# A change to a kernel

A Trainium2 kernel in raw Bass. Each change is traced through the code before it is run; then its result is given, and at the end why.

## The inputs

From the reference program:

~~~python
D_MODEL = 2048
BATCH = 1
SEQ = 256
DEPTH = 2
CHUNK = 64
Q_BLOCK = 128
N_A = DEPTH // 2
N_B = DEPTH - N_A
RWKV_HEAD = 64
RWKV_HEADS = D_MODEL // RWKV_HEAD
DECAY_LORA = max(32, int(round(1.8 * D_MODEL ** 0.5 / 32)) * 32)
AAA_LORA = max(32, int(round(1.8 * D_MODEL ** 0.5 / 32)) * 32)
GN_EPS = 64e-5
DIFF_HEADS = D_MODEL // 256
DIFF_HEAD_DIM = D_MODEL // DIFF_HEADS // 2
SUBLN_EPS = 1e-5
DEEPNORM_ALPHA = (2.0 * DEPTH) ** 0.25
DEEPNORM_BETA = (8.0 * DEPTH) ** -0.25
LN_EPS = 1e-5
DEPTH_2 = 1
N_META = 16
POOL_WIDTH = D_MODEL // 2
POOL_WINDOWS = (2, 4, 8, 16)
N_POOL_GROUPS = len(POOL_WINDOWS)
POOL_GROUP_DIM = POOL_WIDTH // N_POOL_GROUPS
CONV_WIDTH = D_MODEL // 2
CONV_KERNEL = 31
D_FF = 4 * D_MODEL
IN_COLS = POOL_WIDTH + 2 * CONV_WIDTH + 2 * D_MODEL
RMS_EPS = 1e-6
_drawn_inputs = setup_inputs
def setup_inputs(seed=0):
    out = dict(first_inputs(seed))
    for name, value in second_inputs(seed + 1).items():
        if name != "x":
            out[name + "_2"] = value
    return out
def setup_inputs(seed=0):
    import zlib
    import numpy as np
    out = dict(_drawn_inputs(seed))
    spreads = {}
    factors = {'a_mu_lora': 5.28,
     'a_w1': 8.0,
     'a_w2': 8.0,
     'a_k_k': 7.893,
     'a_k_a': 5.662,
     'a_gn_g': 5.921,
     'a_gn_b': 22.965,
     'b_lambda': 8.0,
     'b_subln_g': 7.82,
     'ln_b': 3.906,
     'b_dw_2': 3.358,
     'conv_ln_b_2': 6.52}
    for name, (base, spread) in spreads.items():
        noise = np.random.default_rng([zlib.crc32(name.encode()), seed]).standard_normal(out[name].shape)
        drawn = base * np.exp(spread * noise) if base else spread * noise
        out[name] = __import__('jax').numpy.asarray(drawn.astype(out[name].dtype))
    for name, factor in factors.items():
        out[name] = (out[name] * factor).astype(out[name].dtype)
    return out
~~~

## The kernel

This version passes the check below. Parts that the changes do not touch are left out, as marked.

~~~python
from contextlib import ExitStack
import numpy as np
import concourse.bass as bass
from concourse import mybir
F32 = mybir.dt.float32
F32R = mybir.dt.float32r
ALU = mybir.AluOpType
ACT = mybir.ActivationFunctionType
AX = mybir.AxisListType
P = 128
T = 256
C = 2048
KT = C // P
# ... lines 14 to 16 left out
META = 16
TM = T + META
FF = 4 * C
RING = 4
SLABS = 8
# ... lines 22 to 25 left out
DH = 128
# ... lines 27 to 53 left out
VECTORS = {"mu_r": 16, "mu_k": 16, "mu_v": 16, "mu_g": 16, "mu_w": 16, "mu_a": 16, "w0": 16, "a0": 16, "k_k": 16,
# ... lines 55 to 68 left out
    def do(self, ins, sig=None):
        sig = sig or self.own
        ins.then_inc(sig.sem, 1)
        sig.n += 1
        self.past.append((sig.sem, sig.n))
    def prev(self, back=1):
        self.eng.wait_ge(*self.past[-back])
def program(nc, ins, out):
    ctx = ExitStack()
    with ctx:
        def sb(name, shape, dt=F32):
            return ctx.enter_context(nc.sbuf_tensor(name, shape, dt))
        def sem(name):
            return ctx.enter_context(nc.semaphore(name))
# ... lines 83 to 87 left out
        M = sb("M", [P, KT, N])
# ... lines 89 to 92 left out
        with nc.sbuf_tensor("act_hi", [P, KT, TM], F32R) as ahi, nc.sbuf_tensor("act_lo", [P, KT, TM], F32R) as alo:
            pass
        work = sb("work", [P, 2 * KT * TM])
        with nc.sbuf_tensor("regions_r", [P, 7, 4096], F32R) as RR:
            pass
        R = sb("regions", [P, 7, 4096])
        ps = ctx.enter_context(nc.psum_tensor("ps", [P, 8, 512], F32))
# ... lines 100 to 106 left out
        def bank(b, n=1):
            return ps[:, b, :] if n == 1 else ps[:, b:b + n, :].rearrange("p b n -> p (b n)")
        raw_loaded = [sem(f"raw_loaded{q}") for q in range(RING)]
        hi_ready, lo_ready, slab_used = sem("hi_ready"), sem("lo_ready"), sem("slab_used")
# ... lines 111 to 117 stand in the diff
            xh_ready n_hi q4_ready th_ready acc_act
            acc_dve extra_loaded meta_loaded grp_loaded lam_ready lam_exp lam_done sc_mm
            sc_read sc_ready e_ready at_ready att_mm attT_ready o_mm ostd_ready on_ready ot_mm ot_ready zb_ready
# ... lines 121 to 123 left out
        S = {n: sem(n) for n in names}
        block = ctx.enter_context(nc.Block())
        G0 = {}
        g_at = 0
        for name, n in (("k", 4), ("r", 4), ("v", 4), ("g", 4), ("wout", 4), ("ks", 4), ("vs", 4), ("q", 4), ("gb", 4), ("bout", 4),
                        ("cv", 4), ("pool", 2), ("gates", 8), ("pc", 4), ("wo", 4), ("up0", 8), ("down0", 8), ("up1", 8),
                        ("down1", 8)):
            G0[name] = g_at
            g_at += n
        GROUPS = g_at
# ... lines 134 to 140 stand in the diff
        ACC_ACT = {"ks": 4, "vs": 8, "q": 12, "gb": 16, "cv": 20, "pool": 24, "gates": 26, "wo": 34, "up0": 38, "up1": 46}
        ACC_DVE = {"wout": 0, "bout": 3, "pc": 6, "down0": 10, "down1": 14}
# ... lines 143 to 154 stand in the diff
        xk = R[:, 1, :].rearrange("p (k t) -> p k t", k=KT)
        KR = R[:, 2:4, :].rearrange("p a n -> p (a n)").rearrange("p (j a t) -> p j a t", j=KT, a=2)
        by_two = lambda t_, n: t_.rearrange("p (i c a t) -> p i c a t", i=n, c=4, a=2)
# ... lines 158 to 175 left out
        H = R[:, 4, :].rearrange("p (k t) -> p k t", k=KT)
        xre = R[:, 5, :].rearrange("p (k t) -> p k t", k=KT)
        r6 = lambda at, n: R[:, 6, at:at + n]
        fold_acc, fold_tmp, cmean, accQ, accS = (r6(256, 512), r6(768, 512), r6(1280, T), r6(1536, T),
                                                        r6(1792, T))
        sq1 = [r6(2048 + T * i, T) for i in range(4)]
        sqq, r2 = (r6(3072, 1024), M[:].rearrange("p k n -> p (k n)")), r6(0, T)
        dsum, lnrow = r6(0, T), r6(128, P)
        dg = r6(768, 512).rearrange("p (b a t) -> p b a t", b=2, a=2)
        mean2, msq2, var2, std2, rstd2, nb2 = (small[:, 240 + 2 * i:242 + 2 * i] for i in range(6))
        q4, q4sq = small[:, 252:254], small[:, 254:256]
        lnc = lambda n: lnv[:, 16 * n:16 * n + 16]
        LN_G, LN_B, POST, GG, BG, GP = (0, 1), (2, 3), 4, 5, 6, 7
# ... lines 189 to 225 left out
        qT, kT, gbT = four_k(0), four_k(1), four_k(3)
        vS = R[:, 2, :].rearrange("p (b n) -> p b n", b=2)
        a5 = lambda at, n: R[:, 5, at:at + n]
        sc = a5(0, 768).rearrange("p (m k) -> p m k", m=2)
        es = a5(768, 768).rearrange("p (m k) -> p m k", m=2)
# ... lines 231 to 236 stand in the diff
        ssr = sm(32, 8).rearrange("p (b c) -> p b c", b=2)
        rsm, rstd_, rrstd, mss, mstd, mrstd = sm(40, 2), sm(42, 2), sm(44, 2), sm(46, 1), sm(47, 1), sm(48, 1)
        junk = M[:].rearrange("p k n -> p (k n)")
        rowsB = R[:, 2, :].rearrange("p (a n) -> p a n", a=2)
        vN, x2g, yg, ygg = (four_k(r) for r in (5, 2, 3, 5))
# ... lines 242 to 244 left out
        PAD = TAPS - 1 - META
# ... lines 246 to 249 left out
        cmean, crstd = R[:, 2, 3328:3584], R[:, 2, 3584:3840]
# ... lines 251 to 268 left out
        def split_hi(act, G, q):
            act.wait_ge(raw_loaded[q % RING], 16 * (2 * G + 1 + q // RING))
            if not (isinstance(G, int) and G == 0 and q < RING):
                act.wait_ge(slab_used, SLABS * G + q - RING + 1)
            nc.scalar.activation(whi[:, q % RING], wraw[:, q % RING], ACT.Copy).then_inc(hi_ready, 1)
        def split_lo(dve, G, q):
            dve.wait_ge(hi_ready, SLABS * G + q + 1)
            nc.vector.tensor_tensor(wlo[:, q % RING], wraw[:, q % RING], whi[:, q % RING].bitcast(F32),
                                    ALU.subtract).then_inc(lo_ready, 1)
        def group_slabs(eng, split, G, hook=None, slabs=SLABS, start=0):
            for u in range(start, slabs):
                g, q = (G, RING + u) if u < RING else (G + 1, u - RING)
                if not isinstance(g, int) or g < GROUPS:
                    split(eng, g, q)
                if hook:
                    hook(u)
# ... lines 285 to 384 left out
        def _(pe):
            mm = nc.tensor.matmul
# ... lines 387 to 392 left out
            def ws_group(G, outs, n, xh, xl, x_ready=None, hook=None, half_hook=None, slabs=SLABS):
                for q in range(slabs):
                    pe.wait_ge(lo_ready, SLABS * G + q + 1)
                    for kk in range(2):
                        if x_ready:
                            pe.wait_ge(S["xs_ready"], x_ready(2 * q + kk))
                        for b in range(4):
                            c = slice(b * P, (b + 1) * P)
                            o, opens = outs[b]
                            three(o, whi[:, q % RING, kk, c], wlo[:, q % RING, kk, c], xh[:, 2 * q + kk, 0:n],
                                  xl[:, 2 * q + kk, 0:n], first=q == 0 and kk == 0 and opens,
                                  last=q == SLABS - 1 and kk == 1,
                                  sig=slab_used if kk == 1 and b == 3 else None)
                        if half_hook:
                            half_hook(2 * q + kk)
                    if hook:
                        hook(q)
# ... lines 410 to 432 left out
            def packed(b0):
                return [(ps[:, b0 + b // 2, (b % 2) * T:(b % 2 + 1) * T], b % 2 == 0) for b in range(4)]
            ones, one = cs("ones"), cs("ones")[:, 0:1]
            def keep_warm(n, b, lhs=cs("ones"), rhs=cs("ident")):
                for _ in range(n):
                    mm(ps[:, b, 0:P], lhs, rhs, start=True, stop=True)
            block = lambda t_, tb: t_[:, tb * P:(tb + 1) * P]
            def last_group(G, xh, xl, hook, after):
                outs = [ps[:, b, 0:T] for b in (2, 3, 6, 7)]
                ws_group(G, [(o, True) for o in outs], T, xh, xl, hook=hook, slabs=SLABS - 2)
                for b in range(4):
                    c = slice(b * P, (b + 1) * P)
                    for q in (SLABS - 2, SLABS - 1):
                        if b == 0:
                            pe.wait_ge(lo_ready, SLABS * G + q + 1)
                        for kk in range(2):
                            done = q == SLABS - 1 and kk == 1
                            three(outs[b], whi[:, q % RING, kk, c], wlo[:, q % RING, kk, c], xh[:, 2 * q + kk, 0:T],
                                  xl[:, 2 * q + kk, 0:T], first=False, last=done,
                                  sig=slab_used if b == 3 and kk == 1 else S["tile_mm"] if done else None)
                    after(b)
            def token_sums(i, centred):
                def after(b):
# ... lines 456 to 462 stand in the diff
                    for tb in range(2):
                        mm(ps[:, 5, 2 + tb:3 + tb], block(accQ, tb), one, start=tb == 0, stop=False, skip_group_check=True)
                    for tb in range(2):
                        mm(ps[:, 5, 2 + tb:3 + tb], block(sq1[2], tb), one, start=False, stop=False, skip_group_check=True)
                    if centred:
                        pe.wait_ge(S["d_ready"], 4 * i + 4)
# ... lines 469 to 475 stand in the diff
                return after
            def mean_of(i):
                def hook(q):
                    if q == 1:
                        pe.wait_ge(S["stat_dve"], BY_DVE[f"fold{i}"])
                        mm(ps[:, 4, 0:T], ones, accS, start=True, stop=True).then_inc(S["stat_mm"], 1)
                return hook
            def spread(i, terms):
                for a_, term in enumerate(terms):
                    pe.wait_ge(S["stat_dve"], BY_DVE[f"{term}{i}"])
                    for tb in range(2):
                        m_ = mm(block(ps[:, SPREAD[a_], :], tb), ones, dg[:, tb, a_, :], start=True, stop=True)
                    m_.then_inc(S["stat_mm"], 1)
            by_chunk = lambda name: lambda k: XS[name] + chunk_of[k] + 1
# ... lines 490 to 499 left out
            def lora_zz(q):
                for n_ in (2 * q - 2, 2 * q - 1):
                    i, j2 = divmod(n_, KT // 2)
# ... lines 503 to 643 left out
            for it in range(4):
# ... lines 645 to 675 left out
                for f in range(2):
                    pe.wait_ge(S["am_ready"], 6 * it + 5 + f)
                    if it < 3:
                        pe.wait_ge(S["tok_ready"], 4 * it + f + 1)
                    m_ = within_tokens(f, f, am(1), value, last=it == 0)
                    m_.then_inc(S["first_mm"] if it else S["w_mm"], 1)
                for f in range(2):
                    within_tokens(f, 4 + f, am(2), value, last=False).then_inc(S["first_mm"], 1)
                if it:
                    pe.wait_ge(S["m_sb"], 2 * it)
                    pe.wait_ge(S["first_mm"], 4 * it)
                    into_tokens((0, 1), 0, chan(KR, 0, ts), state, first=False, sig=S["w_mm"])
                    pe.wait_ge(S["first_mm"], 4 * it + 2)
                    into_tokens((0, 1), 4, chan(KR, 1, ts), state, first=False, last=False, sig=S["state_mm"])
                if it < 3:
                    pe.wait_ge(S["tok_ready"], 4 * it + 4)
# ... lines 692 to 696 left out
                if it:
                    pe.wait_ge(S["state_mm"], 2 * it)
# ... lines 699 to 703 left out
            def turn_y(j2):
                pe.wait_ge(S["yn_ready"], min(4 + j2 // 2, 6))
                if j2 >= 6:
                    pe.wait_ge(S["z_f"], j2 - 5)
# ... lines 708 to 715 left out
            def lnv_turn(q):
                if q == 3:
                    pe.wait_ge(S["row_loaded"], 80)
                    nc.tensor.transpose(ps[:, 6, 0:80], lnrow[0:80, :], cs("ident")[0:80, 0:80]).then_inc(S["stat_mm"], 1)
            for s in range(3):
                if s == 2:
                    pe.wait_ge(S["acc_dve"], 1)
                ws_group(G0["wout"] + s, packed(2 * (s % 2)), T, ahi, alo, (lambda k: XS["z"] + k // 2 + 1) if s == 0 else None,
# ... lines 724 to 733 stand in the diff
                    for s in range(2):
# ... lines 735 to 741 stand in the diff
                    wm_group(2 * i + (G0["vs"] + s), [bank(2 * s), bank(2 * s + 1)], ahi, alo)
            def att(t):
                for h in range(AH):
# ... lines 745 to 766 left out
                    if t == FIRST_HEAD + PER * h:
                        pe.wait_ge(acc_act, ACC_ACT["q"] + h // 2 + 1)
# ... lines 769 to 774 left out
            for s in range(8):
                pe.wait_ge(acc_act, ACC_ACT["q"] + s - 1)
# ... lines 777 to 843 left out
            for s in range(4):
# ... lines 845 to 850 left out
                b0 = 4 * (s % 2)
# ... lines 852 to 922 left out
        def _(act):
            a = nc.scalar.activation
            st = Steps(act, S["act_step"])
# ... lines 926 to 976 left out
            for s in range(4):
                G = G0["k"] + s
# ... lines 979 to 991 left out
            def key_part(t):
# ... lines 993 to 1005 left out
                if w == 2:
                    if g:
                        act.wait_ge(S["kp_dve"], 2 * g)
                    for b in range(4):
                        st.do(a(tile_of(by_two(tmpA[3], 2), b), tile_of(Bc, 4 * g + b), ACT.Identity, scale=ve("k_a", 4 * g + b),
                                bias=ka1[:, 4 * g + b:4 * g + b + 1]), sig["kp_act"] if b == 3 else None)
# ... lines 1012 to 1038 left out
            for s in range(4):
                G = G0["v"] + s
# ... lines 1041 to 1050 left out
            def bonus(c, h0, h1):
# ... lines 1052 to 1055 left out
                for h in range(h0, h1):
                    i, f = divmod(h, 2)
                    at = KT * c + h
                    st.do(a(bonus_of(c)[:, h * N:(h + 1) * N], V[:, c, i, f * N:(f + 1) * N], ACT.Identity, scale=rk_sums[:, at:at + 1],
                            bias=v_mean[:, at:at + 1]),
# ... lines 1061 to 1092 left out
            for s in range(4):
                G = G0["g"] + s
# ... lines 1095 to 1135 left out
            def z_hi(j2):
                act.wait_ge(S["z_f"], j2 + 1)
# ... lines 1138 to 1146 left out
            def mean_hook(i):
                def hook(u):
                    if u == 0:
                        act.wait_ge(S["stat_mm"], MM[f"mean{i}"])
                        st.do(a(cmean, ps[:, 4, 0:T], ACT.Copy, scale=1.0 / (12 * P)), sig["stat_act"])
                    if u in (1, 2, 3):
                        act.wait_ge(S["stat_dve"], BY_DVE[f"cen{i}_{u - 1}"])
                        square_quad(H[:, 4 * u - 4:4 * u, :])
                return hook
            quads = [0]
            def square_quad(src_, bufs=sqq):
                if quads[0] > 1:
# ... lines 1159 to 1165 stand in the diff
                    act.wait_ge(S["stat_dve"], BY_DVE[f"var{i}"])
                    st.do(a(std2, var2, ACT.Sqrt, bias=eps5), sig["stat_act"])
                else:
                    act.wait_ge(S["stat_mm"], MM["sumq2"])
                    st.do(a(std2, ps[:, 5, 2:4], ACT.Sqrt, bias=eps6, scale=1.0 / C), sig["stat_act"])
# ... lines 1171 to 1177 stand in the diff
                    st.prev()
                    st.do(a(ahi[:, k0:k1, 0:T], src_[:, k0:k1, :], ACT.Copy), sig["n_hi"])
                    if c >= 3:
                        split_hi(act, nxt, c + 1)
            def centred_tile(i):
                def tile(n):
                    act.wait_ge(S["d_ready"], 4 * i + n + 1)
                    st.do(a(sq1[n], H[:, 12 + n, :], ACT.Square), sig["sq1_ready"])
                return tile
            def lnv_copy(u):
# ... lines 1188 to 1198 stand in the diff
                    group_slabs(act, split_hi, G, (lambda u, s=s: hook(8 * s + u)) if hook else None, start=start if s == 0 else 0)
                    act.wait_ge(slab_used, SLABS * (G + 1))
# ... lines 1201 to 1207 stand in the diff
            scale = DH ** -0.5
            def att(t):
                for h in range(AH):
# ... lines 1211 to 1241 left out
            def four_hi(src_, k0, c, ready, n, done, G):
                act.wait_ge(ready, n)
                act.wait_ge(slab_used, SLABS * G + (k0 + 4 * c) // 2 + 2)
                st.do(a(ahi[:, k0 + 4 * c:k0 + 4 * c + 4, 0:T], src_, ACT.Copy), done)
            def gb_evac(s):
                st.do(a(gbT[:, 4 * s:4 * s + 4, :], tiles(s), ACT.Silu), sig["acc_act"])
# ... lines 1248 to 1263 left out
            for s in range(3):
                group_slabs(act, split_hi, G0["bout"] + s)
                if s == 0:
                    meta_norm()
# ... lines 1268 to 1274 stand in the diff
                    act.wait_ge(S["acc_dve"], ACC_DVE["down1"] + c + 1)
                    for tb in range(2):
                        st.prev()
# ... lines 1278 to 1289 left out
            def rms_act(t):
                for c in {4: (0, 1), 5: (2,), 6: (3,)}.get(t, ()):
                    act.wait_ge(S["sq_free"], quads[0] - 1)
                    for k in range(4 * c, 4 * c + 4):
                        st.do(a(sqq[quads[0] % 2][:, (k % 4) * T:(k % 4 + 1) * T], H[:, k, :], ACT.Square, bias=lnc(LN_B[1])[:, k:k + 1],
                                scale=lnc(LN_G[1])[:, k:k + 1]), sig["sqq_ready"] if k % 4 == 3 else None)
                    quads[0] += 1
                if t == 9:
                    act.wait_ge(S["stat_mm"], MM["sumq_rms"])
                    st.do(a(std2, ps[:, 0, 0:2], ACT.Sqrt, bias=eps6, scale=1.0 / C), sig["stat_act"])
                if t == 11:
                    act.wait_ge(S["stat_mm"], MM["scale_rms"])
                    st.do(a(r2, ps[:, 1, 0:T], ACT.Copy), sig["stat_act"])
                if t in (12, 13, 14, 15):
                    c = t - 12
                    act.wait_ge(S["xh_ready"], XH["rms"] + c + 1)
                    act.wait_ge(slab_used, SLABS * (G0["cv"] + 1) + 2 * c + 2)
# ... lines 1307 to 1314 left out
                st.do(a(dst[:, 4 * (s % 4):4 * (s % 4) + 4, :], tiles(s), ACT.Sigmoid), sig["acc_act"])
# ... lines 1316 to 1361 left out
            for s in range(3):
                group_slabs(act, split_hi, G0["wo"] + s, wo_hook(s))
                act.wait_ge(slab_used, SLABS * (G0["wo"] + s + 1))
# ... lines 1365 to 1370 left out
            def wo_last(n):
                if n < 3:
                    act.wait_ge(S["tile_mm"], 9 + n - 2)
                else:
# ... lines 1375 to 1381 stand in the diff
                if half or s >= 2:
                    act.wait_ge(S["f_sq"], 8 * half + s - 1)
                st.do(a(frel[s % 2], bank(2 * (s % 2), 2), ACT.Relu), sig["acc_act"])
# ... lines 1385 to 1388 left out
            def residual(t):
                if t in (8, 9, 10, 11):
                    c = t - 8
                    act.wait_ge(S["xh_ready"], XH["res"] + c + 1)
                    square_quad(H[:, 4 * c:4 * c + 4, :], sqh)
                if t in (42, 46, 50, 54):
                    c = (t - 42) // 4
                    act.wait_ge(S["stat_mm"], MM[f"turn{c}"])
# ... lines 1397 to 1401 left out
            for tb in range(2):
                act.wait_ge(S["acc_dve"], ACC_DVE["down1"] + 4 + tb)
# ... lines 1404 to 1410 left out
        def _(dve):
            tt, ts_, stt = nc.vector.tensor_tensor, nc.vector.tensor_scalar, nc.vector.scalar_tensor_tensor
            st = Steps(dve, S["dve_step"])
# ... lines 1414 to 1420 left out
            def shifted(stage, u):
                dve.wait_ge(S["xp_ready"], SLABS * stage + u + 1)
                for k in (2 * u, 2 * u + 1):
                    x_ = mixed(stage, k)[:, 1:T]
# ... lines 1425 to 1473 left out
            def key_part(t):
# ... lines 1475 to 1477 left out
                j4 = slice(4 * g, 4 * g + 4)
# ... lines 1479 to 1508 left out
            for s in range(4):
                group_slabs(dve, split_lo, G0["r"] + s, r_hook(s))
                j4 = slice(4 * s, 4 * s + 4)
# ... lines 1512 to 1515 left out
            def unit_keys(g):
                j4 = slice(4 * g, 4 * g + 4)
# ... lines 1518 to 1605 left out
                st.do(nc.vector.tensor_reduce(inv[:, :, 0:t, t], prod, AX.X, ALU.add), sig["inv_ready"] if t == 15 else None)
# ... lines 1607 to 1649 left out
            def state(it):
                for p in range(2):
                    dve.wait_ge(S["m_mm"], 2 * it + p + 1)
                    new, add = M[:, p::2, :], heads(bank(6 + p), 8)
                    if it:
                        st.do(tt(new, new, add, ALU.add))
                        st.prev()
                        add = new
# ... lines 1658 to 1683 left out
            def z_full(j2):
                if 2 * j2 % EARLY == 0:
                    dve.wait_ge(S[f"late_loaded{2 * j2 // EARLY}"], 16)
                dve.wait_ge(S["zt_mm"], j2 + 1)
# ... lines 1688 to 1713 left out
            tiles = lambda s: ps[:, 2 * (s % 2):2 * (s % 2) + 2, :].rearrange("p b (c t) -> p (b c) t", c=2)
# ... lines 1715 to 1727 left out
            def fold_squares(c, n, bufs=sqq, done=sig["accq_ready"]):
                dve.wait_ge(S["sqq_ready"], folds[0] + 1)
                buf = bufs[folds[0] % 2]
# ... lines 1731 to 1739 stand in the diff
                    if extra:
                        extra(s)
                    dve.wait_ge(slab_used, SLABS * (G0[name] + s + 1))
                    j4 = slice(4 * s, 4 * s + 4)
                    st.do(stt(H[:, j4, :], other[:, j4, :], ALPHA, tiles(s), ALU.mult, ALU.add), sig["acc_dve"])
                    st.prev()
                    fold(s, 3, flat2(H[:, 4 * s:4 * s + 2, :]), flat2(H[:, 4 * s + 2:4 * s + 4, :]), accS, sig["stat_dve"])
                def hook(u):
                    if u == 0:
                        if extra:
                            extra(3)
                        dve.wait_ge(S["stat_act"], BY_ACT[f"mean{i}"])
                        st.prev()
                        st.do(stt(H[:, 12:16, :], other[:, 12:16, :], ALPHA, cmean.unsqueeze(1).broadcast_to([P, 4, T]), ALU.mult, ALU.subtract))
# ... lines 1754 to 1759 stand in the diff
                for n in range(4):
                    if n < 3:
                        dve.wait_ge(S["tile_mm"], 3 * i + n + 1)
# ... lines 1763 to 1779 stand in the diff
                    st.do(ts_(dg[:, tb, a_, :], cs("ident"), val[:, tb:tb + 1], None, ALU.mult), sig["stat_dve"] if tb else None)
            def inverse_std(name):
                dve.wait_ge(S["stat_act"], BY_ACT[name])
                st.do(nc.vector.reciprocal(rstd2, std2))
# ... lines 1784 to 1790 stand in the diff
                                ("s", 3), ("x", 5), ("l", 4), ("s", 4), ("x", 6), ("l", 5), ("s", 5), ("l", 6), ("s", 6), ("s", 7)):
                    if what == "x":
                        scale_chunk(*CHUNKS[n])
                    elif what == "l":
                        lo_chunk(i, n, src_)
                    else:
# ... lines 1797 to 1806 stand in the diff
                    st.do(tt(x_, x_, over(0, k0, k1), ALU.mult))
                    dve.wait_ge(S["stat_mm"], MM[f"shift{i}"])
                    st.prev()
                    st.do(tt(x_, x_, over(1, k0, k1), ALU.add), sig["xh_ready"])
                norm_dve(i, nxt, scale_chunk, src_)
# ... lines 1812 to 1827 stand in the diff
            for i in range(2):
                st.do(tt(lam[:, 2 * i, :], lam[:, 2 * i, :], lam[:, 2 * i + 1, :], ALU.mult))
# ... lines 1830 to 1836 left out
            scale = DH ** -0.5
# ... lines 1838 to 1876 left out
            def zmul(s):
                dve.wait_ge(S["acc_act"], ACC_ACT["gb"] + s + 1)
                dve.wait_ge(S["ot_ready"], 2 * s + 2)
                j4 = slice(4 * s, 4 * s + 4)
# ... lines 1881 to 1909 left out
            def rms_dve(t):
# ... lines 1911 to 1914 left out
                if t in (12, 13, 14, 15):
                    c = t - 12
                    j4 = slice(4 * c, 4 * c + 4)
                    dve.wait_ge(S["stat_act"], BY_ACT["r2"])
                    st.do(tt(vN[:, j4, :], vN[:, j4, :], r2.unsqueeze(1).broadcast_to([P, 4, T]), ALU.mult), sig["xh_ready"])
# ... lines 1920 to 1926 stand in the diff
                    dve.wait_ge(S["acc_act"], ACC_ACT["cv"] + s + 1)
                    x_ = A2[:, 4 * s:4 * s + 4, PAD + META:]
                    st.do(tt(x_, x_, r2.unsqueeze(1).broadcast_to([P, 4, T]), ALU.mult))
# ... lines 1930 to 1932 left out
            def cv_gate(s):
                dve.wait_ge(S["acc_act"], ACC_ACT["cv"] + 3 + s)
                x_ = A2[:, 4 * s:4 * s + 4, PAD:]
# ... lines 1936 to 1938 left out
            def conv_steps(n, limit):
                for _ in range(n):
# ... lines 1941 to 1943 left out
                    for j in (2 * pair, 2 * pair + 1):
                        w_ = ve("w_dw")[:, j * TAPS + tap:j * TAPS + tap + 1]
                        x_ = A2[:, j, tap:tap + T]
# ... lines 1947 to 1954 left out
            group_slabs(dve, split_lo, G0["cv"] + 3, lambda u: conv_steps(2, 62))
# ... lines 1956 to 1959 left out
            def pool_steps():
                dve.wait_ge(S["acc_act"], ACC_ACT["pool"] + 2)
                for g, w in enumerate(WINDOWS):
                    z, span, k = pz[:, 2 * g:2 * g + 2, :], 1, 0
                    cur = z
                    while span < w:
                        nxt = pt[k % 2]
# ... lines 1967 to 2006 left out
            for s in range(4):
                group_slabs(dve, split_lo, G0["pc"] + s, (lambda u: m_chunk((u - 1) // 2) if u in (1, 3, 5) else None) if s == 3 else None)
                dve.wait_ge(slab_used, SLABS * (G0["pc"] + s + 1))
                j4, b0 = slice(4 * s, 4 * s + 4), 4 * (s % 2)
# ... lines 2011 to 2023 left out
            def post_chunk(k0, k1):
                x_ = ygg[:, k0:k1, :]
# ... lines 2026 to 2030 left out
            def residual(t):
                if t in (4, 5, 6, 7):
                    c = t - 4
                    j4 = slice(4 * c, 4 * c + 4)
# ... lines 2035 to 2065 left out
            for half in range(2):
# ... lines 2067 to 2070 left out
                for s in range(4):
                    for part in range(2):
                        G = G0[f"down{half}"] + 2 * s + part
# ... lines 2074 to 2081 left out
                        st.do(nc.vector.tensor_copy(y_, ps[:, 2 * (s % 2):2 * (s % 2) + 2, :]), sig["acc_dve"])
# ... lines 2083 to 2108 left out
    def tiles(a):
        return np.asarray(a).reshape(-1, P).T
# ... lines 2111 to 2119 left out
    packed = [tiles(v[n]) for n in VECTORS if n != "w_dw"]
# ... lines 2121 to 2134 left out
~~~

## The check

Each version is built for the chip and then run in the instruction-level simulator with its race detector on. The run must end, and the outputs must be finite and agree with the reference within bounds. A version can fail by a data race, a semaphore race, a deadlock, NaN or inf, wrong values, a read of memory that it has not written, or a refusal by the build. The simulator fills memory that was never written with NaN and refuses most reads of bytes that still belong to an earlier tile.

## Change 1, to the kernel above

~~~diff
--- before.py
+++ after.py
@@ -111,7 +111,7 @@
         names = """vec_loaded params_loaded x_loaded0 x_loaded1 x_loaded2 x_loaded3 w1_loaded lora_loaded rest_ready xp_ready
             xm_ready xa_ready xa_hi xs_ready lora_z lora_h lora_zz lora_s1 dec_done kraw_ready kp_act kp_dve acc_free_dve
             act_step dve_step gi_ready ss_done sq_ready rn_ready rnr_ready rnx_ready rnx_bc bcm_ready rk_ready rk_bc rk_taken gain_loaded
-            bonus_ready late_loaded0 late_loaded1 silu_ready gate_stored ab_mm ab_ready ab_stored ab_loaded ab_packed inv_ready inv_ones v_centred blocks_mm blocks_ready am_mm am_ready first_mm state_mm tok_mm tok_ready lv_y lv_ysb lv_z
+            bonus_ready late_loaded0 late_loaded1 silu_ready gate_stored ab_mm ab_ready ab_stored ab_loaded ab_packed inv_ready inv_ones v_centred ks_fixed blocks_mm blocks_ready am_mm am_ready first_mm state_mm tok_mm tok_ready lv_y lv_ysb lv_z
             lv_m lv_t gn_var gn_std warm_ready w_mm w_sb u_mm u_sb y_mm y_sb m_mm m_sb yn_ready zt_mm z_f
             z_hi row_loaded out_stored x_reloaded stat_mm stat_act stat_dve
             sqq_ready sq_free accq_ready tile_mm d_ready sq1_ready
@@ -134,7 +134,7 @@
         CHUNKS = ((0, 1), (1, 2), (2, 4), (4, 6), (6, 8), (8, 12), (12, 16))
         chunk_of = [n for n, (k0, k1) in enumerate(CHUNKS) for _ in range(k0, k1)]
         XS, at_ = {}, 0
-        for name, n in (("k", 8), ("r", 8), ("v", 8), ("g", 8), ("z", 8), ("ln0", 7), ("z2", 4), ("u1", 7), ("u1b", 4), ("pc", 4),
+        for name, n in (("k", 8), ("r", 8), ("v", 8), ("g", 8), ("z", 8), ("ln0", 8), ("ln0b", 4), ("z2", 4), ("u1", 7), ("u1b", 4), ("pc", 4),
                         ("m", 4), ("u2", 7)):
             XS[name] = at_
             at_ += n
@@ -143,12 +143,13 @@
         count = lambda text: {n: i + 1 for i, n in enumerate(text.split())}
         MM = count("""rows mean0 sumd0 sumq0 scale0 shift0 mean1 sumd1 sumq1 scale1 shift1 sumq_rms scale_rms sumq2 scale2
             sumq_res turn0 turn1 turn2 turn3""")
-        BY_ACT = count("rows mean0 std0 mean1 std1 std_rms r2 std2")
+        BY_ACT = count("rows mean0 std0 over0 mean1 std1 std_rms r2 std2")
         BY_DVE = count("""fold0 cen0_0 cen0_1 cen0_2 var0 scale0 shift0 fold1 cen1_0 cen1_1 cen1_2 var1 scale1 shift1 scale_rms
             scale2""")
         SPREAD = (4, 6)
+        KS0_BANKS = (0, 1, 4, 5)
         SS_AT = (5, 10, 15, 20)
-        XH = {"ln0": 0, "u1": 7, "rms": 14, "u2": 18, "res": 25}
+        XH = {"ln0": 0, "u1": 4, "rms": 11, "u2": 15, "res": 22}
         W_in = ins["a_w_in"]
         xT_ap = ins["xT"]
         xT = R[:, 0, :].rearrange("p (k t) -> p k t", k=KT)
@@ -231,6 +232,8 @@
         attn, attT, t1, dist, On = a5(1536, 384), a5(1920, 384), a5(2304, 384), a5(2688, 384), a5(3072, 512)
         lam = a5(3584, 512).rearrange("p (a n) -> p a n", a=4)
         osq = a5(3584, 256)
+        rs_row, nb_row = a5(0, T), a5(T, T)
+        ks_cols = a5(2 * T, 8).rearrange("p (b a) -> p b a", b=4)
         sm = lambda at, n: small[:, 64 + at:64 + at + n]
         mx, nmx, rsum, rrec, oss, ostd, orstd = sm(0, 4), sm(4, 4), sm(8, 4), sm(12, 4), sm(16, 2), sm(18, 2), sm(20, 2)
         sub1, nlam, lsum, lexp, eps5, eps6 = sm(22, 2), sm(24, 1), sm(26, 2), sm(28, 2), sm(30, 1), sm(31, 1)
@@ -456,7 +459,7 @@
                     if b < 3:
                         return
                     pe.wait_ge(S["accq_ready"], (1, 2, 4)[i])
-                    pe.wait_ge(S["sq1_ready"], 4 * i + 3)
+                    pe.wait_ge(S["sq1_ready"], 4 * i - 1)
                     if centred:
                         for tb in range(2):
                             mm(ps[:, 0, tb:tb + 1], block(dsum, tb), one, start=tb == 0, stop=False, skip_group_check=True)
@@ -469,7 +472,7 @@
                         for tb in range(2):
                             m_ = mm(ps[:, 0, tb:tb + 1], block(H[:, 15, :], tb), one, start=False, stop=True, skip_group_check=True)
                         m_.then_inc(S["stat_mm"], 1)
-                    pe.wait_ge(S["sq1_ready"], 4 * i + 4)
+                    pe.wait_ge(S["sq1_ready"], 4 * i)
                     for tb in range(2):
                         m_ = mm(ps[:, 5, 2 + tb:3 + tb], block(sq1[3], tb), one, start=False, stop=True, skip_group_check=True)
                     m_.then_inc(S["stat_mm"], 1)
@@ -724,10 +727,7 @@
                          lnv_turn if s == 1 else (lambda q: [turn_y(2 * q + e) for e in range(2)] if q in (2, 3) else None) if s == 0 else None)
             pe.wait_ge(S["acc_dve"], 2)
             pe.wait_ge(S["stat_act"], BY_ACT["rows"])
-            last_group(G0["wout"] + 3, ahi, alo, mean_of(0), token_sums(0, True))
-            keep_warm(4, 1)
-            spread(0, ("scale", "shift"))
-            keep_warm(7, 1)
+            last_group(G0["wout"] + 3, ahi, alo, mean_of(0), lambda b: None)
             four_each = lambda name: lambda k: XS[name] + k // 4 + 1
             def ws_four(name, x_ready=None):
                 with pe.Fori(0, 2) as i:
@@ -735,7 +735,31 @@
                         pe.wait_ge(acc_act, 2 * i + (ACC_ACT[name] + s - 1))
                         ws_group(2 * i + (G0[name] + s), packed(2 * s), T, ahi, alo, x_ready)
             acc_act, acc_dve = S["acc_act"], S["acc_dve"]
-            ws_four("ks", by_chunk("ln0"))
+            def ln0_sums(h):
+                if h == 5:
+                    pe.wait_ge(S["accq_ready"], 1)
+                    for tb in range(2):
+                        m_ = mm(ps[:, 2, tb:tb + 1], block(dsum, tb), one, start=True, stop=True)
+                    m_.then_inc(S["stat_mm"], 1)
+                    for tb in range(2):
+                        m_ = mm(ps[:, 3, 2 + tb:3 + tb], block(accQ, tb), one, start=True, stop=True)
+                    m_.then_inc(S["stat_mm"], 1)
+                if h == 8:
+                    for a_, term in enumerate(("scale0", "shift0")):
+                        pe.wait_ge(S["stat_dve"], BY_DVE[term])
+                        for tb in range(2):
+                            m_ = mm(block(ps[:, 6 + a_, :], tb), ones, dg[:, tb, a_, :], start=True, stop=True)
+                        m_.then_inc(S["stat_mm"], 1)
+            pe.wait_ge(S["acc_dve"], 3)
+            pe.wait_ge(S["stat_act"], BY_ACT["mean0"])
+            ws_group(G0["ks"], [(ps[:, b, 0:T + 2], True) for b in KS0_BANKS], T + 2, ahi, alo,
+                     lambda k: XS["ln0"] + (k // 2 + 2 if k < 12 else 8), None, ln0_sums)
+            pe.wait_ge(S["stat_dve"], BY_DVE["var0"])
+            ws_group(G0["ks"] + 1, packed(2), T, ahi, alo, four_each("ln0b"))
+            pe.wait_ge(S["stat_act"], BY_ACT["over0"])
+            ws_group(G0["ks"] + 2, packed(6), T, ahi, alo)
+            pe.wait_ge(acc_act, ACC_ACT["ks"] + 2)
+            ws_group(G0["ks"] + 3, packed(2), T, ahi, alo)
             with pe.Fori(0, 2) as i:
                 for s in range(2):
                     pe.wait_ge(acc_act, 2 * i + (ACC_ACT["vs"] + s - 1))
@@ -1159,7 +1183,7 @@
                     act.wait_ge(S["sq_free"], quads[0] - 1)
                 st.do(a(bufs[quads[0] % 2].rearrange("p (b t) -> p b t", b=4), src_, ACT.Square), sig["sqq_ready"])
                 quads[0] += 1
-            def norm_act(i, nxt, affine, src_, tiles_done):
+            def norm_act(i, nxt, nxt_in, affine, src_, tiles_done):
                 for n in range(4):
                     tiles_done(n)
                 if i < 2:
@@ -1171,7 +1195,7 @@
                 for q in (2, 3):
                     split_hi(act, nxt, q)
                 for c, (k0, k1) in enumerate(CHUNKS):
-                    act.wait_ge(S["xh_ready"], (XH["ln0"], XH["u1"], XH["u2"])[i] + c + 1)
+                    act.wait_ge(S["xh_ready"], XH[nxt_in] + c + 1)
                     for k in range(k0, k1):
                         if affine:
                             affine(k)
@@ -1188,11 +1212,54 @@
                 if u == 5:
                     act.wait_ge(S["stat_mm"], MM["rows"])
                     st.do(a(lnv[:, 0:80], ps[:, 6, 0:80], ACT.Copy), sig["stat_act"])
+            def ln0_columns(u):
+                if u == 0:
+                    act.wait_ge(S["stat_act"], BY_ACT["rows"])
+                    for col, row in ((T, LN_G[0]), (T + 1, LN_B[0])):
+                        st.do(a(ahi[:, :, col], lnc(row), ACT.Copy), sig["n_hi"] if col > T else None)
             for s in range(3):
-                group_slabs(act, split_hi, G0["wout"] + s, lnv_copy if s == 1 else None, start=0 if s else RING)
-            group_slabs(act, split_hi, G0["wout"] + 3, mean_hook(0), slabs=6)
-            norm_act(0, G0["ks"], lambda k: st.do(a(H[:, k, :], H[:, k, :], ACT.Identity, bias=lnc(LN_B[0])[:, k:k + 1],
-                                                    scale=lnc(LN_G[0])[:, k:k + 1])), H, centred_tile(0))
+                group_slabs(act, split_hi, G0["wout"] + s, (None, lnv_copy, ln0_columns)[s], start=0 if s else RING)
+            def gained_tiles(k0, k1):
+                act.wait_ge(slab_used, SLABS * (G0["wout"] + 3) + (k1 + 1) // 2)
+                for k in range(k0, k1):
+                    st.do(a(ahi[:, k, 0:T], H[:, k, :], ACT.Copy, scale=lnc(LN_G[0])[:, k:k + 1]), sig["n_hi"] if k == k1 - 1 else None)
+            def early_tiles(u):
+                if u == 0:
+                    act.wait_ge(S["stat_mm"], MM["mean0"])
+                    st.do(a(cmean, ps[:, 4, 0:T], ACT.Copy, scale=1.0 / (12 * P)), sig["stat_act"])
+                act.wait_ge(S["stat_dve"], BY_DVE[f"cen0_{u // 2}"])
+                gained_tiles(2 * u, 2 * u + 2)
+                if u in (2, 3, 5):
+                    c = {2: 0, 3: 1, 5: 2}[u]
+                    square_quad(H[:, 4 * c:4 * c + 4, :])
+            group_slabs(act, split_hi, G0["wout"] + 3, early_tiles, slabs=6)
+            for q in (2, 3):
+                split_hi(act, G0["ks"], q)
+            act.wait_ge(S["d_ready"], 4)
+            square_quad(H[:, 12:16, :])
+            gained_tiles(12, 16)
+            def ln0_chunk(c):
+                act.wait_ge(S["xh_ready"], XH["ln0"] + c + 1)
+                for k in range(4 * c, 4 * c + 4):
+                    st.do(a(H[:, k, :], H[:, k, :], ACT.Identity, bias=lnc(LN_B[0])[:, k:k + 1], scale=lnc(LN_G[0])[:, k:k + 1]))
+                st.prev()
+                act.wait_ge(slab_used, SLABS * G0["ks"] + 2 * c + 2)
+                st.do(a(ahi[:, 4 * c:4 * c + 4, 0:T], H[:, 4 * c:4 * c + 4, :], ACT.Copy), sig["n_hi"])
+            def ln0_act(t):
+                if t == 2:
+                    act.wait_ge(S["stat_dve"], BY_DVE["var0"])
+                    st.do(a(std2, var2, ACT.Sqrt, bias=eps5), sig["stat_act"])
+                if t == 4:
+                    act.wait_ge(S["stat_mm"], MM["shift0"])
+                    st.do(a(rs_row, ps[:, 6, 0:T], ACT.Copy))
+                    st.do(a(nb_row, ps[:, 7, 0:T], ACT.Copy), sig["stat_act"])
+                    st.prev()
+                if t in (4, 6, 8, 10):
+                    ln0_chunk((t - 4) // 2)
+                if t == 15:
+                    act.wait_ge(S["ks_fixed"], 1)
+                    for b in range(4):
+                        st.do(a(kT[:, b, :], kT[:, b, :], ACT.Identity, bias=ks_cols[:, b, 1:2]), sig["acc_act"] if b == 3 else None)
             def evac_stage(name, n, evac, hook=None, start=0):
                 for s in range(n):
                     G = G0[name] + s
@@ -1201,7 +1268,12 @@
                     evac(s)
             two = lambda s: ps[:, 2 * (s % 2):2 * (s % 2) + 2, :]
             tiles = lambda s: ps[:, 2 * (s % 2):2 * (s % 2) + 2, :].rearrange("p b (c t) -> p (b c) t", c=2)
-            evac_stage("ks", 4, lambda s: st.do(a(kT[:, 4 * s:4 * s + 4, :], tiles(s), ACT.Copy), sig["acc_act"]), start=4)
+            for s in range(4):
+                group_slabs(act, split_hi, G0["ks"] + s, (lambda u, s=s: ln0_act(8 * s + u)) if s < 2 else None)
+                if s:
+                    act.wait_ge(slab_used, SLABS * (G0["ks"] + s + 1))
+                    b0 = 6 if s == 2 else 2
+                    st.do(a(kT[:, 4 * s:4 * s + 4, :], ps[:, b0:b0 + 2, :].rearrange("p b (c t) -> p (b c) t", c=2), ACT.Copy), sig["acc_act"])
             evac_stage("vs", 4, lambda s: st.do(a(vS[:, :, s * GW:(s + 1) * GW], two(s), ACT.Copy), sig["acc_act"]))
             act.wait_ge(S["lam_ready"], 1)
             st.do(a(lexp, lsum, ACT.Exp), sig["lam_exp"])
@@ -1268,7 +1340,7 @@
                 if s == 2:
                     meta_turned()
             group_slabs(act, split_hi, G0["bout"] + 3, mean_hook(1), slabs=6)
-            norm_act(1, G0["cv"], lambda k: st.do(a(vN[:, k, :], H[:, k, :], ACT.Identity, bias=lnc(BG)[:, k:k + 1],
+            norm_act(1, G0["cv"], "u1", lambda k: st.do(a(vN[:, k, :], H[:, k, :], ACT.Identity, bias=lnc(BG)[:, k:k + 1],
                                                     scale=lnc(GG)[:, k:k + 1])), vN, centred_tile(1))
             def squares(cols):
                 for c in cols:
@@ -1375,7 +1447,7 @@
                     act.wait_ge(slab_used, SLABS * (G0["wo"] + 4))
                 st.do(a(sq1[n], last_at[n], ACT.Square), sig["sq1_ready"])
                 wo_tile(n, last_at[n], 12 + n, ((ygg, GP), (yg, POST)) if n < 3 else ((ygg, GP),))
-            norm_act(2, G0["up0"], None, ygg, wo_last)
+            norm_act(2, G0["up0"], "u2", None, ygg, wo_last)
             wo_tile(3, last_at[3], 15, ((yg, POST),))
             st.do(a(std2[:, 0:1], eps6, ACT.Sqrt), sig["acc_act"])
             def up_evac(half, s):
@@ -1731,9 +1803,14 @@
                 fold(c, n, buf[:, 0:512], buf[:, 512:1024], accQ, done, sig["sq_free"])
                 folds[0] += 1
             def add_square(i, n):
-                dve.wait_ge(S["sq1_ready"], 4 * i + n + 1)
+                dve.wait_ge(S["sq1_ready"], 4 * i + n - 3)
                 st.prev()
                 st.do(tt(accQ, accQ, sq1[n], ALU.add), sig["accq_ready"] if n == 1 else None)
+            def lo_tiles(k0, k1):
+                dve.wait_ge(S["n_hi"], 2 + k0 // 2 if k0 < 12 else 8)
+                for k in range(k0, k1):
+                    st.do(stt(alo[:, k, 0:T], H[:, k, :], lnc(LN_G[0])[:, k:k + 1], ahi[:, k, 0:T].bitcast(F32), ALU.mult, ALU.subtract),
+                          sig["xs_ready"] if k == k1 - 1 else None)
             def add_residual(i, name, other, extra=None):
                 for s in range(3):
                     group_slabs(dve, split_lo, G0[name] + s, start=RING if s + i == 0 else 0)
@@ -1754,6 +1831,11 @@
                     if u < 3:
                         j4 = slice(4 * u, 4 * u + 4)
                         st.do(tt(H[:, j4, :], H[:, j4, :], cmean.unsqueeze(1).broadcast_to([P, 4, T]), ALU.subtract), sig["stat_dve"])
+                    if i == 0:
+                        lo_tiles(2 * u, 2 * u + 2)
+                        if u in (3, 4):
+                            fold_squares(u - 3, 4)
+                        return
                     for c in {2: (0,), 3: (1, 2)}.get(u, ()):
                         fold_squares(c, 3, done=None)
                 group_slabs(dve, split_lo, G0[name] + 3, hook, slabs=6)
@@ -1763,17 +1845,24 @@
                     else:
                         dve.wait_ge(slab_used, SLABS * (G0[name] + 4))
                     st.do(tt(H[:, 12 + n, :], H[:, 12 + n, :], last_at[n], ALU.add), sig["d_ready"])
-                    if n in (1, 2):
+                    if i == 0 and n:
+                        st.prev()
+                        st.do(tt(dsum, H[:, 12, :] if n == 1 else dsum, H[:, 12 + n, :], ALU.add))
+                    elif n in (1, 2):
                         st.prev()
                         st.do(tt(dsum, H[:, 12, :] if n == 1 else dsum, H[:, 12 + n, :], ALU.add))
                         add_square(i, n - 1)
+                if i == 0:
+                    return
+                moments(i, 0, 5)
+            def moments(i, d_bank, q_bank):
                 dve.wait_ge(S["stat_mm"], MM[f"sumd{i}"])
-                st.do(ts_(mean2, ps[:, 0, 0:2], 1.0 / C, None, ALU.mult))
+                st.do(ts_(mean2, ps[:, d_bank, 0:2], 1.0 / C, None, ALU.mult))
                 st.prev()
                 st.do(tt(msq2, mean2, mean2, ALU.mult))
                 dve.wait_ge(S["stat_mm"], MM[f"sumq{i}"])
                 st.prev()
-                st.do(stt(var2, ps[:, 5, 2:4], 1.0 / C, msq2, ALU.mult, ALU.subtract), sig["stat_dve"])
+                st.do(stt(var2, ps[:, q_bank, 2:4], 1.0 / C, msq2, ALU.mult, ALU.subtract), sig["stat_dve"])
             def diagonal(a_, val):
                 st.prev()
                 for tb in range(2):
@@ -1784,7 +1873,7 @@
                 diagonal(0, rstd2)
             def lo_chunk(i, c, src_):
                 k0, k1 = CHUNKS[c]
-                dve.wait_ge(S["n_hi"], (0, 7, 18)[i] + c + 1)
+                dve.wait_ge(S["n_hi"], (0, 12, 23)[i] + c + 1)
                 st.do(tt(alo[:, k0:k1, 0:T], src_[:, k0:k1, :], ahi[:, k0:k1, 0:T].bitcast(F32), ALU.subtract), sig["xs_ready"])
             def norm_dve(i, nxt, scale_chunk, src_):
                 for what, n in (("x", 0), ("x", 1), ("l", 0), ("x", 2), ("l", 1), ("x", 3), ("l", 2), ("s", 2), ("l", 3), ("x", 4),
@@ -1797,10 +1886,12 @@
                         split_lo(dve, nxt, n)
             def over(a_, k0, k1):
                 return ps[:, SPREAD[a_], 0:T].unsqueeze(1).broadcast_to([P, k1 - k0, T])
-            def ln_dve(i, nxt, src_):
+            def scale_and_shift(i):
                 inverse_std(f"std{i}")
                 st.do(stt(nb2, mean2, -1.0, rstd2, ALU.mult, ALU.mult))
                 diagonal(1, nb2)
+            def ln_dve(i, nxt, src_):
+                scale_and_shift(i)
                 def scale_chunk(k0, k1):
                     x_ = H[:, k0:k1, :]
                     dve.wait_ge(S["stat_mm"], MM[f"scale{i}"])
@@ -1812,16 +1903,49 @@
             dve.wait_ge(S["x_reloaded"], 16)
             def row_products(s):
                 if s == 2:
+                    dve.wait_ge(S["n_hi"], 1)
+                    st.do(tt(alo[:, :, T], lnc(LN_G[0]), ahi[:, :, T].bitcast(F32), ALU.subtract))
+                    st.do(tt(alo[:, :, T + 1], lnc(LN_B[0]), ahi[:, :, T + 1].bitcast(F32), ALU.subtract), sig["xs_ready"])
                     dve.wait_ge(S["stat_act"], BY_ACT["rows"])
                     st.do(tt(lnc(GG), lnc(LN_G[1]), ve("g_pre_mix"), ALU.mult))
                     st.do(tt(lnc(BG), lnc(LN_B[1]), ve("g_pre_mix"), ALU.mult))
                     st.do(tt(lnc(GP), lnc(POST), ve("g_pre_mlp"), ALU.mult))
             add_residual(0, "wout", xre, row_products)
-            ln_dve(0, G0["ks"], H)
+            for q in (2, 3):
+                split_lo(dve, G0["ks"], q)
+            def ln0_dve(t):
+                if t in (0, 1):
+                    fold_squares(2 + t, 4)
+                if t == 0:
+                    lo_tiles(12, 16)
+                if t == 2:
+                    moments(0, 2, 3)
+                    scale_and_shift(0)
+                if t in (4, 6, 8, 10):
+                    c = (t - 4) // 2
+                    x_ = H[:, 4 * c:4 * c + 4, :]
+                    dve.wait_ge(S["stat_mm"], MM["shift0"])
+                    st.do(tt(x_, x_, ps[:, 6, 0:T].unsqueeze(1).broadcast_to([P, 4, T]) if c == 0 else rs_row.unsqueeze(1).broadcast_to([P, 4, T]), ALU.mult))
+                    st.prev()
+                    st.do(tt(x_, x_, ps[:, 7, 0:T].unsqueeze(1).broadcast_to([P, 4, T]) if c == 0 else nb_row.unsqueeze(1).broadcast_to([P, 4, T]), ALU.add),
+                          sig["xh_ready"])
+                if t in (5, 7, 9, 11):
+                    c = (t - 5) // 2
+                    j4 = slice(4 * c, 4 * c + 4)
+                    dve.wait_ge(S["n_hi"], 8 + c + 1)
+                    st.do(tt(alo[:, j4, 0:T], H[:, j4, :], ahi[:, j4, 0:T].bitcast(F32), ALU.subtract), sig["xs_ready"])
+                if t in (12, 13):
+                    b = KS0_BANKS[2 * (t - 12)]
+                    j2 = slice(2 * (t - 12), 2 * (t - 12) + 2)
+                    dve.wait_ge(slab_used, SLABS * (G0["ks"] + 1))
+                    st.do(nc.vector.tensor_copy(ks_cols[:, j2, :], ps[:, b:b + 2, T:T + 2]))
+                    st.do(tt(kT[:, j2, :], ps[:, b:b + 2, 0:T], rs_row.unsqueeze(1).broadcast_to([P, 2, T]), ALU.mult))
+                    st.prev()
+                    for k in range(2 * (t - 12), 2 * (t - 12) + 2):
+                        st.do(stt(kT[:, k, :], nb_row, ks_cols[:, k, 0:1], kT[:, k, :], ALU.mult, ALU.add), sig["ks_fixed"] if k == 3 else None)
             slabs = lambda name, n: [group_slabs(dve, split_lo, G0[name] + s) for s in range(n)]
-            group_slabs(dve, split_lo, G0["ks"], start=4)
-            for s in range(1, 4):
-                group_slabs(dve, split_lo, G0["ks"] + s)
+            for s in range(4):
+                group_slabs(dve, split_lo, G0["ks"] + s, (lambda u, s=s: ln0_dve(8 * s + u)) if s < 2 else None)
             st.do(ts_(sub1, ve("subln"), 1.0 - LAM_INIT, None, ALU.mult))
             slabs("vs", 4)
             dve.wait_ge(S["extra_loaded"], 48)
@@ -1920,7 +2044,7 @@
                 if t in (13, 14, 15, 16):
                     c = t - 13
                     j4 = slice(4 * c, 4 * c + 4)
-                    dve.wait_ge(S["n_hi"], 14 + c + 1)
+                    dve.wait_ge(S["n_hi"], 19 + c + 1)
                     st.do(tt(alo[:, j4, 0:T], vN[:, j4, :], ahi[:, j4, 0:T].bitcast(F32), ALU.subtract), sig["xs_ready"])
                 if t in (17, 19):
                     s = (t - 17) // 2
~~~

### Trace

**Step 1. The diff in order.**
- Names: semaphore `ks_fixed`. `XS`: "ln0" 7→8, new "ln0b" 4.
- `BY_ACT` gains `over0`; `KS0_BANKS=(0,1,4,5)`; `XH` is renumbered.
- New `rs_row`, `nb_row`, `ks_cols` in region 5, bytes of `xre`/`sc`.
- `token_sums`: `sq1_ready` counts drop by 4. The wout tail loses sums, spread and `keep_warm`.
- PE: ks group 0 on N=258 with `ln0_sums`; ks 1, 2, 3 on banks 2-3, 6-7, 2-3.
- ACT: `ln0_columns`, `early_tiles`, `gained_tiles`, `ln0_chunk`, `ln0_act`, new evacuation.
- DVE: `lo_tiles`, four folds for i=0, `moments`, `ln0_dve`; later `n_hi` bases 12, 19, 23.

**Step 2. Algebra of ks group 0.** The operand is g·H (centred), plus column T = g and T+1 = b. The result should be rstd·W(gH) + nb·W(g) + W(b). DVE multiplies by `rs_row`, adds `nb_row` times `ks_cols[:, k, 0:1]`, and ACT adds bias `ks_cols[:, b, 1:2]`. With `LN_G[0]`=0 and `LN_B[0]`=2 the rows are right. Banks: t=12 takes 0:2, t=13 takes `KS0_BANKS[2]`=4, so 4:6, matching outs b=0..3. The width is 258 of 512 fp32 in a bank and of `TM`=272. The algebra agrees.

**Step 3. Counts of `n_hi`.** Columns 1 (only `col > T`), six early pairs reach 7, tiles 12-15 reach 8, four `ln0_chunk` reach 12. `lo_tiles` waits 2+k0//2: 2 at k0=0, 7 at 10, then 8. `lo_chunk` i=1 starts at 12, seven more give 19, rms four give 23. All agree.

**Step 4. `xs_ready` and `xh_ready`.** ln0: one for columns, six pairs, one last = 8. PE asks k//2+2, so k=0→2, k=10→7, k≥12→8. ln0b: four at t=5,7,9,11, and `four_each` asks k//4+1. `xh_ready`: 4, then 11, 15, 22, as `XH` says.

**Step 5. Does `accq_ready` rise four times, letting PE through at h=5 early?** `fold(s, 3, ..., accS, sig["stat_dve"])` runs three times while `BY_DVE` counts one `fold0`, so the signal belongs to the last chunk. The body is left out. With n=4 the increment comes at chunk 3, t=1. PE's `accq_ready` ≥ 1 therefore means all four folds, and the i=1 constant 2 still fits. `sq1_ready` now has none for i=0, so 4i-1, 4i and 4i+n-3 fit for i=1 and 2.

**Step 6. Overwriting `ahi` during wout+3.** `gained_tiles(0,2)` waits for slab 1, (2,4) for 2, (12,16) for 8; tile k is read in slab k//2. `lo_tiles` waits for `n_hi`, which follows that wait. H is centred in time: ACT waits `cen0_{u//2}`, chunk 0 for tiles 0-3, chunk 1 from tile 4. Squares at u=2,3,5 use chunks 0,1,2, already centred. Covered.

**Step 7. Square buffers.** The third square (ACT u=5) needs `sq_free` 1, from DVE u=3; the fourth needs 2, from u=4. Neither DVE hook waits on those later squares. DVE's in-place multiply of H at t=4 follows `sqq_ready` 4 and `n_hi` 8, so ACT's reads are over. The shift in buffer parity later meets `sqh` and uses of M in lines left out; the printed counters follow it.

**Step 8. Can ks 0 deadlock?** PE at h=5 is past slab 2's `slab_used`. DVE t=1 needs hi q=5, which needs slab 1: met. ACT t=2 splits q=6 after slab 2: met, then Sqrt after `var0`. DVE t=2 needs `sumd0`, `sumq0`, issued at h=5, then `std0`. PE runs slab 3 on a lo already made and at h=8 waits for `scale0`, `shift0`. ACT t=4 splits (ks+1,0), needing slab 4, which completes after h=8. Then chunk 0 waits for DVE t=4, whose split uses ACT's already issued hi. No cycle.

**Step 9. ks 1.** ACT t=8 needs ks1 slab 0, which needs ln0b 1 from t=5. t=10 needs slab 2 (k=4,5), ln0b 2 from t=7. t=12 needs slab 4, ln0b 3 from t=9. t=14 needs slab 6, ln0b 4 from t=11. ACT t=15 needs `ks_fixed` from DVE t=13. Every dependence points backward.

**Step 10. PSUM reuse.** ks0 opens banks 0,1 after `acc_dve` 3, bank 4 after `mean0`. Sums go to banks 2,3 after `accq_ready`, later than DVE's reads of the last tiles; so do 6,7 at h=8. The second `start=True` in bank 2 clears bits, not data (the Trainium skill, "PSUM — Partial Sum Buffer"), and nothing accumulates there. ks1 enters 2,3 after `var0`, the last read of them. ks2 enters 6,7 after `over0`; DVE's own reads there at t=4 are closed by ln0b in ks1. ks3 waits for ACC+2, which is bias then s=1. vs starts at count 7, after `ks_fixed` closed banks 0,1,4,5.

**Step 11. Do ACT and DVE share banks 6 and 7?** Both wait only for `shift0`, then ACT copies the rows while DVE t=4, c=0 reads the same banks. That same page says two engines reading one bank and quadrant at once collide on silicon. The accesses are both reads; no bytes change, so an ordering detector has no write to object to. Whether the simulator models a read-read collision is not shown. This is the real hazard left.

**Step 12. `rs_row` before its reader.** DVE t=6 names no `over0` wait. At t=5 it waited for `n_hi` 9, issued after ACT's `st.prev()` on the `nb_row` copy; the row copy precedes that on ACT's strict FIFO. Region 5's `xre` was last read at hook u=0. `ks_cols` is copied before the two later instructions and a `st.prev()`.

**Step 13. Operands.** `stt` and `tt` each take at most one PSUM tensor. Copy with a per-partition scale fits the engine's scale operand. Columns T, T+1 of `ahi` and `alo` are written before ks0 reads them, disjoint from wout's 0:T. Aliases of `work` there are in lines left out.

**Step 14. Weighing.** Counts, slab order and bank reuse all close. The riskiest new access is the pair of reads of banks 6 and 7; later writes there are closed by `over0` and by the ln0b waits. A pass is forecast, with a bank conflict as the main alternative.

Verdict before the run: it passes the check (chance of passing: 66 in 100).

### Result

The version failed with a data race.

~~~text
PsumBankConflict: PSUM bank conflict (core 0): DVE READ(ps) and the earlier Activation READ(ps) both use PSUM bank 6, partitions 0-31, and nothing orders them: the earlier instruction is Activation instruction #569 and engine DVE is only synchronized with Activation instructions through #568.
Prior Instruction I-20512 : ACT Activation wait:S[stat_mm]>=6 out=[dt.float32@regions_set+20480:[[28672, 128], [1, 256]]] in=[dt.float32@ps_set+3072:[[4096, 128], [1, 256]], 0, 1, 0] func=ActivationFunctionType.Copy  update:S[act_step]++1
Current Instruction I-24221 : DVE TensorTensor wait:S[stat_mm]>=6 out=[dt.float32@regions_set+16384:[[28672, 128], [1, 1024]]] in=[dt.float32@regions_set+16384:[[28672, 128], [1, 1024]], dt.float32@ps_set+3072:[[4096, 128], [0, 4], [1, 256]]] op=AluOpType.mult  update:S[dve_step]++1
~~~

## Trying a fix

Step 11 names this fault: I-20512 is ACT's `rs_row` copy and I-24221 DVE's first multiply at `t == 4`. Both read bank 6 after only `stat_mm>=6`, `shift0`. Their `nb_row` and addition twins repeat it in bank 7, so chunk 0 must use the rows after `over0`.

~~~diff
--- before.py
+++ after.py
@@ -1925,8 +1925,8 @@
                     c = (t - 4) // 2
                     x_ = H[:, 4 * c:4 * c + 4, :]
-                    dve.wait_ge(S["stat_mm"], MM["shift0"])
-                    st.do(tt(x_, x_, ps[:, 6, 0:T].unsqueeze(1).broadcast_to([P, 4, T]) if c == 0 else rs_row.unsqueeze(1).broadcast_to([P, 4, T]), ALU.mult))
+                    dve.wait_ge(S["stat_act"], BY_ACT["over0"])
+                    st.do(tt(x_, x_, rs_row.unsqueeze(1).broadcast_to([P, 4, T]), ALU.mult))
                     st.prev()
-                    st.do(tt(x_, x_, ps[:, 7, 0:T].unsqueeze(1).broadcast_to([P, 4, T]) if c == 0 else nb_row.unsqueeze(1).broadcast_to([P, 4, T]), ALU.add),
+                    st.do(tt(x_, x_, nb_row.unsqueeze(1).broadcast_to([P, 4, T]), ALU.add),
                           sig["xh_ready"])
                 if t in (5, 7, 9, 11):
~~~

Only ACT now reads banks 6 and 7 for the rows, and `over0`, count 4 of `stat_act`, follows both copies. ACT reaches them before it waits for `xh_ready`, so the new wait makes no cycle, and `shift0` stays implied. No count or space changes. The main risk is a later fault that this stop hid, in the `ks_cols` correction or in a left-out user of region 5 or M. Chance of passing: 70 in 100.

The patched version passed the check.

The run confirms that ordering DVE's chunk 0 behind `over0` closes the reported conflict; the patched version was not run on a chip. The patch cures the fault: DVE no longer reads banks 6 and 7 there. The bank 7 half was not tested alone. It gives up a possible overlap, since DVE's first multiply now waits for both ACT row copies.

## Why change 1 failed

The rule, from the message and the Trainium skill's page "PSUM — Partial Sum Buffer": accesses by two engines to one bank and 32-partition quadrant must be ordered, even when both only read. A shared wait on the PE's `shift0` orders each reader after the PE, not one reader after the other.

Before the change DVE read the spread terms through `over`, and no printed ACT line copied them.

A chip could be harmed: that page measures a ScalarE read with a VectorE read in one bank and quadrant as `PSUM_COLLISION`, with mostly wrong data, when the streams overlap.

The trace in hindsight. Step 11 found the exact pair, quoted the right banks and the right page, then let it go: "The accesses are both reads; no bytes change, so an ordering detector has no write to object to". That assumed a detector of bytes only. The check's failure list does not name a PSUM bank conflict, but the run reports this one as a data race. The code showed no line that orders the two readers: DVE's c == 0 branch waited for `MM["shift0"]` alone, while `over0` is raised only after both ACT copies.

Step 14 then said "Counts, slab order and bank reuse all close", although step 11 had left a hazard open, and it offered the later writes closed by `over0` and the ln0b waits as the safeguard. Those waits order the PE's writes, not the two readers. Step 12's ordering through `n_hi` 9 holds, but it begins at t=5, one trip after the conflict.

To carry over. When a change lets a second engine access a PSUM bank that another engine also accesses, look for an order between the two, direct or through other waits, in each bank and quadrant they share, whichever columns they use. A shared wait on the producing matmul does not order two readers, and read against read counts.
